# A change to a kernel

A Trainium2 kernel in raw Bass. Each change is traced through the code before it is run; then its result is given, and at the end why.

## The inputs

From the reference program:

~~~python
D_MODEL = 2048
BATCH = 1
SEQ = 256
DEPTH = 1
CHUNK = 64
EPS = 1e-6
MIX_WIDTH = D_MODEL
RET_HEAD_DIM = 128
RET_WIDTH = MIX_WIDTH // 2
RET_HEADS = RET_WIDTH // RET_HEAD_DIM
ROPE_BASE = 10000.0
SWA_HEAD_DIM = 64
SWA_WIDTH = MIX_WIDTH - RET_WIDTH
SWA_HEADS = SWA_WIDTH // SWA_HEAD_DIM
SWA_GQA_RATIO = 8
SWA_KV_HEADS = SWA_HEADS // SWA_GQA_RATIO
SWA_WINDOW = 128
WINDOW_CHUNKS = SWA_WINDOW // CHUNK
RET_COLS = 4 * RET_WIDTH
SWA_Q_COLS = SWA_HEADS * SWA_HEAD_DIM
SWA_KV_COLS = SWA_KV_HEADS * SWA_HEAD_DIM
SWA_COLS = SWA_Q_COLS + 2 * SWA_KV_COLS
IN_COLS = RET_COLS + SWA_COLS
D_FF = ((8 * D_MODEL // 3 + 255) // 256) * 256
CONV_WIDTH = 3
NEG_INF = -1e30
kernel_name = "hybrid_retention_swa_sink_convglu"
_drawn_inputs = setup_inputs
def setup_inputs(seed: int = 0) -> dict:
    key = jax.random.key(seed)
    ks = jax.random.split(key, 13)
    f32 = jnp.float32
    nrm = lambda k, shape: jax.random.normal(k, shape, f32)
    return {
        "x": nrm(ks[0], (BATCH, SEQ, D_MODEL)),
        "ln1": 1.0 + 0.02 * nrm(ks[1], (DEPTH, D_MODEL)),
        "w_in": nrm(ks[2], (DEPTH, D_MODEL, IN_COLS)) * D_MODEL ** -0.5,
        "b_swa": 0.02 * nrm(ks[3], (DEPTH, SWA_COLS)),
        "ret_gn": 1.0 + 0.02 * nrm(ks[4], (DEPTH, RET_WIDTH)),
        "sinks": nrm(ks[5], (DEPTH, SWA_HEADS)),
        "w_out": nrm(ks[6], (DEPTH, MIX_WIDTH, D_MODEL)) * MIX_WIDTH ** -0.5,
        "ln2": 1.0 + 0.02 * nrm(ks[7], (DEPTH, D_MODEL)),
        "w_ffn_in": nrm(ks[8], (DEPTH, D_MODEL, 2 * D_FF)) * D_MODEL ** -0.5,
        "conv_w": nrm(ks[9], (DEPTH, CONV_WIDTH, D_FF)) * CONV_WIDTH ** -0.5,
        "conv_b": 0.02 * nrm(ks[10], (DEPTH, D_FF)),
        "w_ffn_out": nrm(ks[11], (DEPTH, D_FF, D_MODEL)) * D_FF ** -0.5,
        "ln_f": 1.0 + 0.02 * nrm(ks[12], (D_MODEL,)),
    }
def setup_inputs(seed=0):
    import zlib
    import numpy as np
    out = dict(_drawn_inputs(seed))
    spreads = {}
    factors = {'ln1': 2.961,
     'b_swa': 12.85,
     'ret_gn': 6.66,
     'sinks': 64.0,
     'ln2': 10.507,
     'conv_b': 14.99,
     'ln_f': 8.467}
    for name, (base, spread) in spreads.items():
        noise = np.random.default_rng([zlib.crc32(name.encode()), seed]).standard_normal(out[name].shape)
        drawn = base * np.exp(spread * noise) if base else spread * noise
        out[name] = __import__('jax').numpy.asarray(drawn.astype(out[name].dtype))
    for name, factor in factors.items():
        out[name] = (out[name] * factor).astype(out[name].dtype)
    return out
~~~

## The kernel

This version passes the check below. Parts that the changes do not touch are left out, as marked.

~~~python
from contextlib import ExitStack
import numpy as np
import concourse.bass as bass
from concourse import mybir
F32 = mybir.dt.float32
F32R = mybir.dt.float32r
BF16 = mybir.dt.bfloat16
I32 = mybir.dt.int32
ALU = mybir.AluOpType
ACT = mybir.ActivationFunctionType
AX_X = mybir.AxisListType.X
P = 128
D_MODEL = 2048
SEQ = 256
TOK = SEQ // P
KT = D_MODEL // P
COLS = 512
EPS = 1e-6
CHUNK = 64
RET_HEADS = 8
RET_DIM = 128
RET_WIDTH = RET_HEADS * RET_DIM
SWA_HEADS = 16
SWA_DIM = 64
SWA_KV = 2
PAIRS = SWA_HEADS // 2
SWA_Q0 = 4 * RET_WIDTH
SWA_KV0 = SWA_Q0 + SWA_HEADS * SWA_DIM
KV_COLS = 2 * SWA_KV * SWA_DIM
WINDOW = 2 * CHUNK
D_FF = 5632
GROUPS = D_FF // COLS
FT = COLS // P
BLOCKS = D_MODEL // COLS
NEG = -1e30
ROOT_MAGIC = float(0x5F3759DF)
ROOT_STEPS = 9
LAST_STEPS = 6
WARM_UP = 10
KEEP_WARM = 3
HALVED = 2
RAW = 8
SPLIT = 4
KV_TILE = 0
Q_TILE = KV_TILE + 4
HEAD_TILE = Q_TILE + 16
OUT_TILE = HEAD_TILE + 8 * RET_HEADS
FFN_TILE = OUT_TILE + 8 * BLOCKS
GROUP_TILES = 16
DOWN_TILE = FFN_TILE + GROUP_TILES * GROUPS
FFT = D_FF // P
TILES = DOWN_TILE + 2 * FFT
PAIR_RING = 3
DOWN_PAIRS = FFT // 2
LAST_PAIR = 2 * DOWN_PAIRS - 1
S_PAIRS = list(range(3, 18, 2))
S_SLOT = {pair: i for i, pair in enumerate(S_PAIRS)}
S_SUMS = 4
X_ADDS = 6
X_OUT_AT = (20, 43)
GAIN_AT = 18
C_LN1 = 0
C_LN2 = C_LN1 + KT
C_GN = C_LN2 + KT
C_QB = C_GN + RET_HEADS
C_CB = C_QB + PAIRS
C_W01 = C_CB + D_FF // P
C_W2 = C_W01 + 2 * (D_FF // P)
N_COLS = C_W2 + D_FF // P
COL_SETS = [(C_LN1, C_LN2), (C_LN2, C_W01), (C_W01, C_W2), (C_W2, N_COLS)]
OUT_ROWS = [(0, 1), (2, 3), (4, 5), (8, 9), (10, 12), (13, 14), (6, 11), (7, 15)]
OUT_NEEDS = [6, 6, 6, 6, 6, 6, 7, 8]
Y_PARTS0 = [slice(0, 1024), slice(1024, 2048)]
Y_PARTS1 = [slice(0, 512), slice(512, 1280), slice(1280, 2048)]
LAST_BANKS = [(2, 0), (3, 0), (2, 1), (3, 1)]
OUT_ORDER = ([(0, t) for t in range(7)] + [(1, t) for t in range(7)] + [(0, 7), (1, 7)]
             + [(b, t) for b in (2, 3) for t in range(8)])
TURN_AFTER = {17: 0, 19: 1, 26: 2}
def is_seven(pair):
    return pair % DOWN_PAIRS in S_SLOT
def sevens_before(pair):
    return sum(is_seven(p) for p in range(pair))
def is_head_tile(n):
    return HEAD_TILE <= n < OUT_TILE
def landed_value(n):
    return 16 * sum(2 if is_head_tile(m) else 1 for m in range(n % RAW, n + 1, RAW))
def build(nc, x, ln1, w_in, b_swa, ret_gn, sinks, w_out, ln2, w_ffn_in, conv_w, conv_b, w_ffn_out,
# ... lines 88 to 96 left out
    with ExitStack() as ctx:
        def sb(name, shape, dt=F32, scope=ctx):
            return scope.enter_context(nc.sbuf_tensor(name, shape, dt))
        def sem(name):
            return ctx.enter_context(nc.semaphore(name))
        ident = sb("ident", [P, P])
        cols = sb("cols", [P, N_COLS])
# ... lines 104 to 109 left out
        x_res = sb("x_res", [P, TOK, D_MODEL])
# ... lines 111 to 114 left out
        def s1(name, shape, dt=F32):
            return sb(name, shape, dt, part1)
        h_both = s1("h_both", [P, KT, 2, SEQ], F32R)
        h_hi, h_lo = h_both[:, :, 0, :], h_both[:, :, 1, :]
# ... lines 119 to 127 left out
        proj = s1("proj", [P, 2, TOK, 4, P])
# ... lines 129 to 146 left out
        q_t = s1("q_t", [P, PAIRS, SEQ])
# ... lines 148 to 182 left out
        def pair_hi(r):
            return (w_hi[:, 0:2, :], w_hi[:, 2:4, :], w_hi_third[:])[r % PAIR_RING]
        def pair_lo(r):
            return (w_lo[:, 0:2, :], w_lo[:, 2:4, :], w_lo_third[:])[r % PAIR_RING]
        def pair_raw(r):
            n = (DOWN_TILE + 2 * r) % RAW
            return raw[:, n:n + 2, :]
        def part_hi(r):
            return (g_hi[:, 0], g_hi[:, 1], g_hi_third[:])[r % PAIR_RING]
        def part_lo(r):
            return (g_lo[:, 0], g_lo[:, 1], g_lo_third[:])[r % PAIR_RING]
        def g_pair(r):
            kt = 2 * (r % DOWN_PAIRS)
            return g_tok[:, kt:kt + 2, :].rearrange("p k (t n) -> p (k t) n", t=TOK)
        rstd_wide = proj[:, 1].rearrange("p t g n -> p (t g n)")[:, 0:TOK * P].rearrange("p (t n) -> p t n", t=TOK)
        squares = proj[:, 0].rearrange("p t g n -> p (t g n)")[:, 0:COLS].rearrange("p (a n) -> p a n", a=2)
        acc0, acc1, bank_s, bank_tr = (ctx.enter_context(nc.psum_tensor(name, [P, 2, COLS], F32))
                                       for name in ("acc0", "acc1", "bank_s", "bank_tr"))
        acc = [[pair[:, t, :] for t in range(TOK)] for pair in (acc0, acc1)]
        bank_s0, bank_s1, bank_t, bank_r = bank_s[:, 0, :], bank_s[:, 1, :], bank_tr[:, 0, :], bank_tr[:, 1, :]
        turn_banks = [bank_s0, bank_s1, bank_t, bank_r]
        a_banks, b_banks = (acc0, bank_s), (acc1, bank_tr)
        raw_landed = [sem(f"raw_landed{r}") for r in range(RAW)]
        hi_ready = sem("hi_ready")
        lo_ready = sem("lo_ready")
        tile_used = sem("tile_used")
        x_first_landed = sem("x_first_landed")
        kv_first_landed = sem("kv_first_landed")
        half_hi_ready = sem("half_hi_ready")
        half_lo_ready = sem("half_lo_ready")
        x_landed = [sem(f"x_landed{c}") for c in range(BLOCKS)]
        ln1_landed = sem("ln1_landed")
        ident_landed = sem("ident_landed")
        rows_landed = sem("rows_landed")
        bias_landed = sem("bias_landed")
        sink_landed = sem("sink_landed")
        rope_landed = sem("rope_landed")
        mask_landed = sem("mask_landed")
# ... lines 221 to 226 left out
        h_turned = sem("h_turned")
        h_hi_ready = sem("h_hi_ready")
        h_lo_ready = sem("h_lo_ready")
# ... lines 230 to 234 left out
        k_ready = sem("k_ready")
# ... lines 236 to 308 left out
        def _(sp):
            def free_raw(n):
                if not isinstance(n, int) or n >= RAW:
                    sp.wait_ge(lo_ready, n - RAW + 1)
            def load(n, slot, source):
                free_raw(n)
                sp.dma_start(raw[:, slot, :].rearrange("p (t n) -> p t n", n=source.shape[-1]),
                             source).then_inc(raw_landed[slot], 16)
            def load_head(n, slot, head, k):
                free_raw(n)
                for q in range(2):
                    sp.dma_start(raw[:, slot, q * COLS:(q + 1) * COLS].rearrange("p (g n) -> p g n", g=4),
                                 w_head_v[:, 2 * k + q, :, bass.ds(head * RET_DIM, RET_DIM)]
                                 ).then_inc(raw_landed[slot], 16)
            def load_kv(n):
                load(n, n % RAW, w_in_v[:, 4 * n:4 * n + 4, SWA_KV0:SWA_KV0 + KV_COLS])
            def load_q(n):
                b, k = divmod(n - Q_TILE, 8)
                load(n, n % RAW, w_in_v[:, 2 * k:2 * k + 2, SWA_Q0 + b * COLS:SWA_Q0 + (b + 1) * COLS])
            def load_out(n):
                b, t = OUT_ORDER[n - OUT_TILE]
                r0, r1 = OUT_ROWS[t]
                load(n, n % RAW, w_out_v[:, r0:r1 + 1:r1 - r0, b * COLS:(b + 1) * COLS])
            def load_up(n, slot, k, first_col):
                load(n, slot, w_ffn_in_v[:, 2 * k:2 * k + 2, bass.ds(first_col, COLS)])
            def load_down(n, slot, kt, sweep):
                load(n, slot, w_ffn_out_v[:, bass.ds(kt, 1), 2 * sweep * COLS:2 * (sweep + 1) * COLS])
            def load_down_static(m):
                n = DOWN_TILE + m - RAW
                if n >= DOWN_TILE and is_seven((n - DOWN_TILE) // 2):
                    sp.wait_ge(t_sum_ready, 4 * sevens_before((n - DOWN_TILE) // 2 + 1))
                load_down(DOWN_TILE + m, (DOWN_TILE + m) % RAW, m % FFT, m // FFT)
            def load_half(half, x_sem, kv_sem):
                own, w = slice(half * SEQ, (half + 1) * SEQ), slice(half * COLS, (half + 1) * COLS)
                sp.dma_start(x_res[:, :, own], x_v[:, :, own]).then_inc(x_sem, 16)
                sp.dma_start(raw[:, 0, w].rearrange("p (t n) -> p t n", n=KV_COLS),
                             w_in_v[:, 2 * half:2 * half + 2, SWA_KV0:SWA_KV0 + KV_COLS]).then_inc(kv_sem, 16)
            load_half(0, x_first_landed, kv_first_landed)
            load_half(1, x_landed[0], raw_landed[0])
            for c in range(1, BLOCKS):
                own = slice(c * COLS, (c + 1) * COLS)
                sp.dma_start(x_res[:, :, own], x_v[:, :, own]).then_inc(x_landed[c], 16)
                if c == 1:
                    load_kv(KV_TILE + c)
# ... lines 353 to 392 left out
        def _(pe):
            mm, turn = nc.tensor.matmul, nc.tensor.transpose
            def three_pass(out, lhs_hi, lhs_lo, rhs_hi, rhs_lo, first, last):
                mm(out, lhs_hi, rhs_hi, start=first, stop=False, skip_group_check=True)
                mm(out, lhs_hi, rhs_lo, start=False, stop=False, skip_group_check=True)
                return mm(out, lhs_lo, rhs_hi, start=False, stop=last, skip_group_check=True)
            def half_tile(t, slot, banks, act_hi, act_lo, row_blocks, first, last):
                width = 2 * COLS // len(row_blocks)
                for q, kt in enumerate(row_blocks):
                    own, w = slice(t * P, (t + 1) * P), slice(q * width, (q + 1) * width)
                    ins = three_pass(banks[t][:, 0:width], act_hi[:, kt, own], act_lo[:, kt, own],
                                     w_hi[:, slot, w], w_lo[:, slot, w],
                                     first and q == 0, last and q == len(row_blocks) - 1)
                return ins
            def tile(n, slot, banks, act_hi, act_lo, row_blocks, first, last):
                pe.wait_ge(lo_ready, n + 1)
                half_tile(0, slot, banks, act_hi, act_lo, row_blocks, first, last)
                half_tile(1, slot, banks, act_hi, act_lo, row_blocks, first, last).then_inc(tile_used, 1)
            def x_turn(g, before):
                if g >= 4:
                    pe.wait_ge(h_lo_ready, before + g - 3)
                for q in range(2):
                    for t in range(TOK):
                        c = (2 * g + q) * P
                        ins = turn(turn_banks[g % 4][:, (2 * q + t) * P:(2 * q + t + 1) * P],
                                   x_res[:, t, c:c + P], ident[:])
                ins.then_inc(h_turned, 1)
            def cols_turn(i, bank):
                c0, c1 = COL_SETS[i]
                return turn(bank[:, c0:c1], rows[0:c1 - c0, i, :], ident[0:c1 - c0, 0:c1 - c0])
            def q_turn(b):
                pe.wait_ge(q_in_sbuf, TOK * (b + 1))
                if b:
                    pe.wait_ge(q_ready, FT)
                for pair in range(4):
                    for t in range(TOK):
                        out = turn_banks[pair // 2][:, (pair % 2) * SEQ + t * P:(pair % 2) * SEQ + (t + 1) * P]
                        ins = turn(out, proj[:, b, t, pair, :], ident[:])
                    ins.then_inc(q_turned, 1)
            pe.wait_ge(zeros_ready, 1)
            for _ in range(WARM_UP):
                mm(bank_r[:], zeros[:, 0:P], zeros, start=True, stop=True)
            def kv_half(m, half):
                if half == 0:
                    pe.wait_ge(half_lo_ready, m + 1)
                else:
                    pe.wait_ge(lo_ready, m + 1)
                pe.wait_ge(h_lo_ready, 2 * m + half + 1)
                for t in range(TOK):
                    own = slice(t * P, (t + 1) * P)
                    for q in (2 * half, 2 * half + 1):
                        kt, w = 4 * m + q, slice(q * KV_COLS, (q + 1) * KV_COLS)
                        ins = three_pass(acc[1][t][:, 0:KV_COLS], h_hi[:, kt, own], h_lo[:, kt, own],
# ... lines 446 to 470 left out
            for m in range(HALVED, 4):
                pe.wait_ge(h_lo_ready, 2 * m + 2)
                tile(KV_TILE + m, m % SPLIT, acc[1], h_hi, h_lo, range(4 * m, 4 * m + 4), False, m == 3)
            pe.wait_ge(cols_ready, 2)
# ... lines 475 to 496 left out
            def swa_scores(s, j):
                for t in range(TOK):
                    for a, half in ((0, 0), (1, 1), (0, 1), (1, 0)):
                        own, rows_out = (slice(i * CHUNK, (i + 1) * CHUNK) for i in (a, half))
                        chunk = 2 * t + half
                        first_key = max(chunk - 1, 0) * CHUNK
                        ins = mm((bank_s0, bank_s1)[a][rows_out, t * WINDOW:(t + 1) * WINDOW],
                                 q_now[own, j, chunk * CHUNK:(chunk + 1) * CHUNK],
                                 k_heads[own, j, first_key:first_key + WINDOW], start=True, stop=True)
                ins.then_inc(scores_done, 1)
            def qk_turn(s):
                pe.wait_ge(rot_ready, s + 1)
                for w in range(2):
                    for t in range(TOK):
                        ins = turn(bank_t[:, w * SEQ + t * P:w * SEQ + (t + 1) * P], qk_rot[:, t, w, :], ident[:])
                ins.then_inc(qk_turned, 1)
            def ret_scores(s):
                pe.wait_ge(qk_t_ready, s + 1)
                mm(bank_r[:, 0:SEQ], qk_t[:, 1, 0:P], qk_t[:, 0, :], start=True, stop=True)
                mm(bank_r[:, SEQ:SEQ + P], qk_t[:, 1, P:SEQ], qk_t[:, 0, P:SEQ],
                   start=True, stop=True).then_inc(ret_scores_done, 1)
            def probs_turn(s):
                pe.wait_ge(probs_scaled, s + 1)
                for a in range(2):
                    turn(bank_s0[:, (2 * a) * P:(2 * a + 1) * P], probs[:, a, 0:P], ident[:])
                    ins = turn(bank_s0[:, (2 * a + 1) * P:(2 * a + 2) * P], probs[:, a, P:2 * P], ident[:])
                ins.then_inc(probs_turned, 1)
            def ret_values(s, j):
                pe.wait_ge(ret_p_ready, s * 2 + 2)
                pe.wait_ge(qk_t_ready, s + 1)
                mm(bank_t[:, 0:P], ret_p[:, 0:P], proj[:, j, 0, 2, :], start=True, stop=True)
                mm(bank_t[:, P:2 * P], ret_p[:, P:2 * P], proj[:, j, 0, 2, :], start=True, stop=False)
                mm(bank_t[:, P:2 * P], ret_p[:, 2 * P:3 * P], proj[:, j, 1, 2, :],
                   start=False, stop=True).then_inc(ret_done, 1)
# ... lines 531 to 537 left out
                def head(a, first, count):
                    return bank_r[a * SWA_DIM:(a + 1) * SWA_DIM, SEQ + first:SEQ + first + count]
# ... lines 540 to 547 left out
            def mix_turn(s, last=False):
                pe.wait_ge(ret_ready, s + 1)
                if not last:
                    pe.wait_ge(q_now_ready, s + 2)
                for t in range(TOK):
                    ins = turn(bank_r[:, t * P:(t + 1) * P], mix_tok[:, t, :], ident[:])
                ins.then_inc(mix_turned, 1)
            def attention_step(s, j, product, last=False):
                swa_scores(s, j)
                after = {1: (lambda: qk_turn(s),), 2: (lambda: ret_scores(s),),
                         4: (lambda: ret_values(s, j), lambda: probs_turn(s)),
                         7: (lambda: mix_turn(s, last), lambda: swa_values(s, j))}
                for k in range(8):
                    product(k)
                    for piece in after.get(k, ()):
                        piece()
            def head_tile(s, j, k):
                n = HEAD_TILE + 8 + 8 * j + k
                tile(s * 8 + (HEAD_TILE + 8 + k), n % SPLIT, acc[1 - j], h_hi, h_lo,
                     (2 * k, 2 * k + 1), k == 0, k == 7)
            def out_tile(n):
                b, t = OUT_ORDER[n - OUT_TILE]
                pe.wait_ge(mix_lo_ready, 2 * OUT_NEEDS[t])
                if t == 0:
                    if b < 2:
                        pe.wait_ge(head_in_sbuf, TOK * (RET_HEADS - 1 + b))
                    else:
                        pe.wait_ge(out_added, TOK * (b - 1))
                tile(n, n % SPLIT, acc[b % 2], mix_hi, mix_lo, OUT_ROWS[t], t == 0, t == 7)
            def x_turn_block(b):
                pe.wait_ge(out_added, TOK * (b + 1))
                x_turn(2 * b, KT // 2)
                x_turn(2 * b + 1, KT // 2)
            pe.wait_ge(k_ready, 2)
            pe.wait_ge(q_now_ready, 1)
            with pe.Fori(0, RET_HEADS // 2 - 1) as i:
                for j in range(2):
                    s = i * 2 + j
                    attention_step(s, j, lambda k: head_tile(s, j, k))
            attention_step(RET_HEADS - 2, 0, lambda k: head_tile(RET_HEADS - 2, 0, k))
            attention_step(RET_HEADS - 1, 1, lambda k: out_tile(OUT_TILE + k), True)
            for n in range(OUT_TILE + 8, FFN_TILE):
                out_tile(n)
                if n - OUT_TILE in TURN_AFTER:
                    x_turn_block(TURN_AFTER[n - OUT_TILE])
            def up_tile(n, slot, banks, k):
                def whole(last):
                    for q in range(2):
                        for ft in range(FT):
                            ins = mm(banks[ft // 2][:, ft % 2, :], w_hi[:, slot, q * COLS + ft * P:q * COLS + (ft + 1) * P],
                                     h_both[:, 2 * k + q, :, :].rearrange("p a n -> p (a n)"),
                                     start=k == 0 and q == 0, stop=last and q == 1, skip_group_check=True)
                    return ins
                def rest():
                    for q in range(2):
                        for ft in range(FT):
                            ins = mm(banks[ft // 2][:, ft % 2, 0:SEQ], w_lo[:, slot, q * COLS + ft * P:q * COLS + (ft + 1) * P],
                                     h_hi[:, 2 * k + q, :], start=False, stop=False, skip_group_check=True)
                    return ins
# ... lines 607 to 614 left out
            def up_group(group, n, first_slot):
                pe.wait_ge(a_sum_ready, group * 2)
                for k in range(8):
                    up_tile(n + k, (first_slot + k) % SPLIT, a_banks, k)
                pe.wait_ge(b_sum_ready, group * 2)
                for k in range(8):
                    up_tile(n + 8 + k, (first_slot + k) % SPLIT, b_banks, k)
            def down_part(r, half, t, c, banks, first, last):
                own, block = slice(c * COLS, (c + 1) * COLS), 2 * half + t
                return three_pass(banks[c][:, t, :], part_hi(r)[:, block, :], part_lo(r)[:, block, :],
                                  pair_hi(r)[:, half, own], pair_lo(r)[:, half, own], first, last)
            def eight_products(r, banks, first=False, last=False):
                pe.wait_ge(g_lo_ready, r + 1)
                for half in range(2):
                    pe.wait_ge(lo_ready, DOWN_TILE + 2 * r + (half + 1 if r < 2 else 2))
                    for t in range(TOK):
                        for c in range(2):
                            ins = down_part(r, half, t, c, banks, first and half == 0, last and half == 1)
                    ins.then_inc(tile_used, 1)
# ... lines 634 to 636 left out
                def product(out, block, rhs_hi, rhs_lo, starts, stops):
                    return three_pass(out, hi_g[:, block, :], lo_g[:, block, :], rhs_hi, rhs_lo, starts, stops)
# ... lines 639 to 648 left out
            def down_pair(r, banks, others):
                p = r % DOWN_PAIRS
                if is_seven(r):
                    seven_products(r, banks, others, p == S_PAIRS[0], p == S_PAIRS[-1])
                else:
                    eight_products(r, banks, p == 0, p == DOWN_PAIRS - 1)
            for k in range(8):
                pe.wait_ge(h_lo_ready, KT // 2 + max(k + 1, 6))
                up_tile(FFN_TILE + k, (FFN_TILE + k) % SPLIT, a_banks, k)
                if k == 2:
                    x_turn_block(3)
                if k == 6:
                    pe.wait_ge(rstd_wide_ready, 1)
                    pe.wait_ge(h_lo_ready, KT)
                    for t in range(TOK):
                        ins = turn(bank_t[:, t * P:(t + 1) * P], rstd_wide[:, t, :], ident[:])
# ... lines 665 to 693 left out
        def _(act):
            run = nc.scalar.activation
            def hi(n, turn=0, tiles=0, landings=0):
                if n >= TILES:
                    return
                act.wait_ge(raw_landed[n % RAW], turn * landings + landed_value(n))
                if n >= SPLIT:
                    act.wait_ge(tile_used, turn * tiles + (n - SPLIT + 1))
                run(w_hi[:, n % SPLIT, :], raw[:, n % RAW, :], ACT.Copy).then_inc(hi_ready, 1)
            def hi_half(m, half):
                if half == 0 and m == 0:
                    act.wait_ge(kv_first_landed, 16)
                else:
                    act.wait_ge(raw_landed[m], 16)
                own = slice(half * COLS, (half + 1) * COLS)
                run(w_hi[:, m, own], raw[:, m, own], ACT.Copy).then_inc((half_hi_ready, hi_ready)[half], 1)
            def turned_hi(g, column, count):
                act.wait_ge(h_turned, count)
                for q in range(2):
                    kt = 2 * g + q
                    ins = run(h_hi[:, kt, :], turn_banks[g % 4][:, q * SEQ:(q + 1) * SEQ], ACT.Copy,
                              scale=cols[:, column + kt:column + kt + 1])
                ins.then_inc(h_hi_ready, 1)
            def to_sbuf(parity, last_tile, ready):
                act.wait_ge(tile_used, last_tile + 1)
                for t in range(TOK):
                    run(proj[:, parity, t, :, :], acc[parity][t][:].rearrange("p (g n) -> p g n", g=4),
                        ACT.Copy, scale=rstd[:, t:t + 1]).then_inc(ready, 1)
# ... lines 722 to 733 left out
            for t in range(TOK):
                hi(SPLIT + t)
                if t:
                    act.wait_ge(sumsq_ready, t)
                run(x_squares, x_res[:, t, :], ACT.Square, accum_out=sumsq[:, t, 0:1]).then_inc(sumsq_ready, 1)
            for n in range(SPLIT + TOK, Q_TILE + 12):
                hi(n)
# ... lines 741 to 749 left out
            def tanh_gate(s, j):
                act.wait_ge(head_in_sbuf, s * TOK + TOK)
                run(gate_t[:], proj[:, j, :, 3, :], ACT.Tanh, scale=0.5).then_inc(gate_t_ready, 1)
            def exp_scores(s):
                act.wait_ge(sink_in_ready, s + 1)
                for c in range(4):
                    b, a = divmod(c, 2)
                    keys = slice(b * WINDOW, (b + 1) * WINDOW)
                    run(probs[:, a, keys], probs[:, a, keys], ACT.Exp, bias=neg_max[:, c:c + 1],
                        accum_out=p_sum[:, c:c + 1]).then_inc(probs_ready, 1)
                run(sink_e[:], sink_in[:], ACT.Exp).then_inc(probs_ready, 1)
            def norm_probs(s):
                act.wait_ge(r_denom_ready, s + 1)
                for c in range(4):
                    b, a = divmod(c, 2)
                    keys = slice(b * WINDOW, (b + 1) * WINDOW)
                    ins = run(probs[:, a, keys], probs[:, a, keys], ACT.Copy, scale=r_denom[:, c:c + 1])
                ins.then_inc(probs_scaled, 1)
            def qk_out(s):
                act.wait_ge(qk_turned, s + 1)
                run(qk_t[:], bank_t[:].rearrange("p (w n) -> p w n", w=2), ACT.Copy).then_inc(qk_t_ready, 1)
            def probs_out(s):
                act.wait_ge(probs_turned, s + 1)
                run(p_t[:], bank_s0[:].rearrange("p (a b n) -> p a b n", a=2, b=2), ACT.Copy).then_inc(p_t_ready, 1)
            def mix_out(s, pair):
                act.wait_ge(swa_done, s + 1)
                act.wait_ge(mix_turned, s + 1)
                run(mix_hi[:, bass.ds(s, 1), :], bank_r[:, 0:SEQ].rearrange("p (o n) -> p o n", o=1), ACT.Copy,
                    scale=cols[:, bass.ds(s + C_GN, 1)]).then_inc(mix_hi_ready, 1)
                run(mix_hi[:, bass.ds(pair + RET_HEADS, 1), :],
                    bank_r[:, SEQ:2 * SEQ].rearrange("p (o n) -> p o n", o=1), ACT.Copy).then_inc(mix_hi_ready, 1)
            def attention_step(s, j, pair, split, last):
                split(0)
                tanh_gate(s, j)
# ... lines 784 to 801 left out
                    attention_step(i * 2 + j, j, i + 4 * j, lambda k: hi(ahead + 8 * j + k, i, 16, 64), False)
            for s in (RET_HEADS - 2, RET_HEADS - 1):
                attention_step(s, s % 2, s // 2 + 4 * (s % 2), lambda k: hi(ahead + 8 * s + k), s == RET_HEADS - 1)
            def square_sum(b, t, added, count, before):
                act.wait_ge(added, count)
                act.wait_ge(sumsq_ready, before)
                run(squares, x_res[:, t, b * COLS:(b + 1) * COLS].rearrange("p (a n) -> p a n", a=2),
                    ACT.Square, accum_out=sumsq[:, t, b:b + 1]).then_inc(sumsq_ready, 1)
            def last_square_sum(c, t, i):
                act.wait_ge(ffn_added, i + 1)
                act.wait_ge(sumsq_ready, TOK + TOK * BLOCKS + i)
                run(last_squares[:], x_res[:, t, c * COLS:(c + 1) * COLS].rearrange("p (a n) -> p a n", a=2),
                    ACT.Square, accum_out=sumsq[:, t, c:c + 1]).then_inc(sumsq_ready, 1)
            def turned_block(b):
                for g in (2 * b, 2 * b + 1):
                    turned_hi(g, C_LN2, KT // 2 + g + 1)
            for n in range(OUT_TILE + 8, FFN_TILE):
                hi(n + SPLIT)
                b, t = OUT_ORDER[n - OUT_TILE]
                if n - OUT_TILE in TURN_AFTER:
                    turned_block(TURN_AFTER[n - OUT_TILE])
                if t == 7:
                    for t in range(TOK):
                        square_sum(b, t, out_added, TOK * b + t + 1, TOK + TOK * b + t)
            def half_copy(banks, group, half, ready):
                own = slice(2 * half, 2 * half + 2)
                if half == 0 and banks is a_banks:
                    act.wait_ge(g_ready, group * 2)
                run(sums[:, own, :], banks[half][:, :, SEQ:2 * SEQ], ACT.Copy).then_inc(ready, 1)
            def tap2(group, half):
                act.wait_ge(a_norm_ready, group * 2 + (half + 1))
                for ft in (2 * half, 2 * half + 1):
                    ins = run(conv[:, ft, :], sums[:, ft, :], ACT.Copy,
                              scale=cols[:, bass.ds(group * FT + (C_W2 + ft), 1)])
                ins.then_inc(tap2_ready, 1)
            def gelu(group, half):
                act.wait_ge(conv_ready, group * 2 + (half + 1))
                for ft in (2 * half, 2 * half + 1):
                    ins = run(conv[:, ft, :], conv[:, ft, :], ACT.Gelu,
                              bias=cols[:, bass.ds(group * FT + (C_CB + ft), 1)])
                ins.then_inc(gelu_ready, 1)
            def g_round(r):
                if r >= PAIR_RING:
                    act.wait_ge(tile_used, DOWN_TILE + 2 * (r - PAIR_RING + 1))
                if is_seven(r):
                    act.wait_ge(g_sums_ready, S_SUMS)
                ins = run(part_hi(r)[:, 0:4, :], g_pair(r), ACT.Copy)
                if is_seven(r):
                    ins = run(part_hi(r)[:, 4:7, :], g_sums[:, S_SLOT[r % DOWN_PAIRS]], ACT.Copy)
                ins.then_inc(g_hi_ready, 1)
            def hi_pair(r):
                for n in (DOWN_TILE + 2 * r, DOWN_TILE + 2 * r + 1):
                    act.wait_ge(raw_landed[n % RAW], landed_value(n))
                act.wait_ge(tile_used, DOWN_TILE + 2 * max(0, r - PAIR_RING + 1))
                k = sevens_before(r)
                if is_seven(r):
                    act.wait_ge(t_sum_ready, 4 * k + 2)
                run(pair_hi(r), pair_raw(r), ACT.Copy).then_inc(hi_ready, 2)
                if is_seven(r):
                    if k:
                        before = max(p for p in range(r) if is_seven(p))
                        act.wait_ge(tile_used, DOWN_TILE + 2 * (before + 1))
                    act.wait_ge(t_sum_ready, 4 * k + 4)
                    run(t_hi[:], t_sum[:], ACT.Copy).then_inc(t_hi_ready, 1)
            def b_copies(group, tiles_before):
                act.wait_ge(tile_used, tiles_before)
                for half in range(2):
                    half_copy(b_banks, group, half, b_copied)
            def up_group(group, n, turn, last=False):
                for k in range(GROUP_TILES):
                    if k == 0:
                        b_copies(group - 1, turn * GROUP_TILES + n)
                    if k == 8:
                        act.wait_ge(tile_used, turn * GROUP_TILES + (n + 8))
                        for half in range(2):
                            half_copy(a_banks, group, half, a_copied)
# ... lines 878 to 912 left out
            def scale_out(t, part):
                run(y_tok[:, t, part], y_tok[:, t, part], ACT.Copy, scale=rstd[:, t:t + 1]).then_inc(y_by_act, 1)
# ... lines 915 to 927 left out
        def _(dve):
            tt, ts, stt = nc.vector.tensor_tensor, nc.vector.tensor_scalar, nc.vector.scalar_tensor_tensor
            def lo(n, turn=0, tiles=0):
                if n >= TILES:
                    return
                dve.wait_ge(hi_ready, turn * tiles + (n + 1))
                tt(w_lo[:, n % SPLIT, :], raw[:, n % RAW, :], w_hi[:, n % SPLIT, :].bitcast(F32),
                   ALU.subtract).then_inc(lo_ready, 1)
            def lo_half(m, half):
                dve.wait_ge((half_hi_ready, hi_ready)[half], m + 1)
                own = slice(half * COLS, (half + 1) * COLS)
                tt(w_lo[:, m, own], raw[:, m, own], w_hi[:, m, own].bitcast(F32),
                   ALU.subtract).then_inc((half_lo_ready, lo_ready)[half], 1)
            def turned_lo(g, column, count):
                dve.wait_ge(h_hi_ready, count)
                for q in range(2):
                    kt = 2 * g + q
                    ins = stt(out=h_lo[:, kt, :], in0=turn_banks[g % 4][:, q * SEQ:(q + 1) * SEQ],
                              scalar=cols[:, column + kt:column + kt + 1], in1=h_hi[:, kt, :].bitcast(F32),
                              op0=ALU.mult, op1=ALU.subtract)
                ins.then_inc(h_lo_ready, 1)
            def inverse_root(call, value, out, last_done, own=slice(0, TOK)):
                steps = 0
                guess, less_half, product = root_y[:, own], root_h[:, own], root_t[:, own]
                def then_wait(ins):
                    nonlocal steps
                    steps += 1
                    ins.then_inc(root_step, 1)
                    dve.wait_ge(root_step, call * ROOT_STEPS + steps)
                ts(less_half, value, -0.5, None, ALU.mult)
                then_wait(ts(guess.bitcast(I32), value.bitcast(I32), -0.5, ROOT_MAGIC, ALU.mult, ALU.add))
                for newton in range(3):
                    then_wait(tt(product, guess, guess, ALU.mult))
                    then_wait(tt(product, product, less_half, ALU.mult))
                    if newton < 2:
                        then_wait(stt(out=guess, in0=product, scalar=1.5, in1=guess, op0=ALU.add, op1=ALU.mult))
                assert steps == ROOT_STEPS
                stt(out=out, in0=product, scalar=1.5, in1=guess, op0=ALU.add, op1=ALU.mult).then_inc(last_done, 1)
            def last_inverse_rms(t, before, count, which):
                own = slice(t, t + 1)
                guess, less_half, product = root_y[:, own], root_h[:, own], root_t[:, own]
                dve.wait_ge(sumsq_ready, before)
                nc.vector.reduce_sum(sq_sum[:, own], sumsq[:, own, 0:BLOCKS - 1], AX_X).then_inc(sq_sum_ready, 1)
                dve.wait_ge(sq_sum_ready, which - 1)
                ts(sq_sum[:, own], sq_sum[:, own], 1.0 / D_MODEL, EPS, ALU.mult, ALU.add).then_inc(rest_ready, 1)
                dve.wait_ge(rest_ready, t + 1)
                dve.wait_ge(sumsq_ready, count)
# ... lines 975 to 989 left out
                stt(out=rstd[:, own], in0=product, scalar=1.5, in1=guess, op0=ALU.add, op1=ALU.mult
                    ).then_inc(rstd_ready, 1)
            def inverse_rms(squares_counted, which, own=slice(0, TOK)):
                dve.wait_ge(sumsq_ready, squares_counted)
                if which == 1:
                    sums = sumsq[:, :, 0]
                else:
                    nc.vector.reduce_sum(sq_sum[:, own], sumsq[:, own, :], AX_X).then_inc(sq_sum_ready, 1)
                    dve.wait_ge(sq_sum_ready, which - 1)
                    sums = sq_sum[:, own]
                ts(meansq[:, own], sums, 1.0 / D_MODEL, EPS, ALU.mult, ALU.add).then_inc(meansq_ready, 1)
                dve.wait_ge(meansq_ready, which)
                inverse_root(0 if which == 1 else RET_HEADS + which - 1, meansq[:, own], rstd[:, own], rstd_ready, own)
            def cols_out(bank, c0, c1, which):
                dve.wait_ge(cols_turned, which)
                nc.vector.tensor_copy(cols[:, c0:c1], bank[:, c0:c1]).then_inc(cols_ready, 1)
            nc.vector.memset(zeros, 0.0).then_inc(zeros_ready, 1)
            cols_out(acc[0][0], C_LN1, C_LN2, 1)
# ... lines 1008 to 1029 left out
            dve.wait_ge(kv_ready, TOK)
            for d in range(2):
                nc.vector.tensor_copy(k_dup[:, :, :, d, :],
                                      kv_tok[:, :, 0:SWA_KV * SWA_DIM].rearrange("p t (v d) -> p t v d", v=SWA_KV)
                                      ).then_inc(k_dup_ready, 1)
            for n in range(8, 11):
                lo(n)
            dve.wait_ge(k_turned, 1)
            for half in range(2):
                own = slice(64 * half, 64 * half + 64)
                nc.vector.tensor_copy(k_heads[own, :, :],
                                      bank_r[own, :].rearrange("p (v n) -> p v n", v=SWA_KV)).then_inc(k_ready, 1)
            def q_out(b):
                for pair in range(4 * b, 4 * b + 4):
                    dve.wait_ge(q_turned, 4 * b + 4)
                    c = pair % 2 * SEQ
                    ts(q_t[:, pair, :], turn_banks[pair % 4 // 2][:, c:c + SEQ],
                       cols[:, C_QB + pair:C_QB + pair + 1], SWA_DIM ** -0.5, ALU.add, ALU.mult).then_inc(q_ready, 1)
            for n in range(11, 18):
                lo(n)
            q_out(0)
            for n in range(18, 26):
                lo(n)
            q_out(1)
            dve.wait_ge(sink_landed, 16)
            ts(neg_sink[:], neg_sink[:], -1.0, None, ALU.mult).then_inc(neg_sink_ready, 1)
            for n in range(26, HEAD_TILE + 12):
                lo(n)
            dve.wait_ge(neg_sink_ready, 1)
            dve.wait_ge(gain_ready, 1)
            dve.wait_ge(mask_landed, 16)
            dve.wait_ge(rope_landed, 16)
            dve.wait_ge(decay_landed, 16)
            def mask_scores(s):
                dve.wait_ge(scores_done, s + 1)
                for a, bank in enumerate((bank_s0, bank_s1)):
                    tt(probs[:, a, :], bank[:, 0:TOK * WINDOW], mask[:], ALU.add).then_inc(masked, 1)
            def score_max(s, pair):
                dve.wait_ge(masked, s * 2 + 2)
                for b, keys in enumerate((slice(0, WINDOW), slice(WINDOW, 2 * WINDOW))):
                    nc.vector.reduce_max(row_max[:, 2 * b:2 * b + 2], probs[:, :, keys], AX_X).then_inc(row_max_ready, 1)
                sinks2 = neg_sink[:, bass.ds(pair * 2, 2)].unsqueeze(1).broadcast_to([P, TOK, 2])
                dve.wait_ge(row_max_ready, s * 2 + 2)
                stt(out=neg_max[:].rearrange("p (b a) -> p b a", b=TOK),
                    in0=row_max[:].rearrange("p (b a) -> p b a", b=TOK), scalar=-1.0, in1=sinks2,
                    op0=ALU.mult, op1=ALU.min).then_inc(neg_max_ready, 1)
                dve.wait_ge(neg_max_ready, s + 1)
                tt(sink_in[:].rearrange("p (b a) -> p b a", b=TOK),
                   neg_max[:].rearrange("p (b a) -> p b a", b=TOK), sinks2, ALU.subtract).then_inc(sink_in_ready, 1)
            def rotate(s, j):
                dve.wait_ge(head_in_sbuf, s * TOK + TOK)
                tt(rot_a[:], proj[:, j, :, 0:2, :],
                   rope[:, :, 0:1, :].broadcast_to([P, TOK, 2, P]), ALU.mult).then_inc(rot_a_ready, 1)
                dve.wait_ge(rot_a_ready, s + 1)
                dve.wait_ge(rot_b_ready, s * 4 + 4)
                tt(qk_rot[:], rot_a[:], rot_b[:], ALU.add).then_inc(rot_ready, 1)
            def swish(s, j):
                dve.wait_ge(gate_t_ready, s + 1)
                stt(out=gate[:], in0=gate_t[:], scalar=1.0, in1=proj[:, j, :, 3, :],
                    op0=ALU.add, op1=ALU.mult).then_inc(gate_ready, 1)
            def denominators(s):
                dve.wait_ge(probs_ready, s * 5 + 5)
                tt(denom[:], p_sum[:], sink_e[:], ALU.add).then_inc(denom_ready, 1)
                dve.wait_ge(denom_ready, s + 1)
                nc.vector.reciprocal(r_denom[:], denom[:]).then_inc(r_denom_ready, 1)
            def decay_scores(s):
                dve.wait_ge(ret_scores_done, s + 1)
                tt(ret_p[:, 0:2 * P].unsqueeze(1), bank_r[:, 0:2 * P].unsqueeze(1), decay[:, bass.ds(s, 1), :],
                   ALU.mult).then_inc(ret_p_ready, 1)
                tt(ret_p[:, 2 * P:3 * P].unsqueeze(1), bank_r[:, 2 * P:3 * P].unsqueeze(1),
                   decay[:, bass.ds(s, 1), 0:P], ALU.mult).then_inc(ret_p_ready, 1)
            def group_norm(s, split):
# ... lines 1102 to 1108 left out
                dve.wait_ge(o_mv_ready, s * 2 + 2)
                ts(o_var[:], o_mv[:, :, 1], EPS, None, ALU.add).then_inc(o_var_ready, 1)
                dve.wait_ge(o_var_ready, s + 1)
                inverse_root(s + 1, o_var[:], o_rstd[:], o_rstd_ready)
                dve.wait_ge(o_rstd_ready, s + 1)
                for t in range(TOK):
                    ts(o_norm[:, t, :], bank_t[:, t * P:(t + 1) * P], o_mv[:, t, 0:1], o_rstd[:, t:t + 1],
                       ALU.subtract, ALU.mult).then_inc(o_norm_ready, 1)
            def mix_out(s, pair):
                dve.wait_ge(mix_hi_ready, s * 2 + 2)
                own, other = bass.ds(s, 1), bass.ds(pair + RET_HEADS, 1)
                stt(out=mix_lo[:, own, :], in0=bank_r[:, 0:SEQ].unsqueeze(1), scalar=cols[:, bass.ds(s + C_GN, 1)],
                    in1=mix_hi[:, own, :].bitcast(F32), op0=ALU.mult, op1=ALU.subtract).then_inc(mix_lo_ready, 1)
                tt(mix_lo[:, other, :], bank_r[:, SEQ:2 * SEQ].unsqueeze(1), mix_hi[:, other, :].bitcast(F32),
                   ALU.subtract).then_inc(mix_lo_ready, 1)
            def attention_step(s, j, pair, split):
                rotate(s, j)
                mask_scores(s)
# ... lines 1127 to 1137 left out
                split(7)
                mix_out(s, pair)
            ahead = HEAD_TILE + 8 + SPLIT
            with dve.Fori(0, RET_HEADS // 2 - 1) as i:
                for j in range(2):
                    attention_step(i * 2 + j, j, i + 4 * j, lambda k: lo(ahead + 8 * j + k, i, 16))
            for s in (RET_HEADS - 2, RET_HEADS - 1):
                attention_step(s, s % 2, s // 2 + 4 * (s % 2), lambda k: lo(ahead + 8 * s + k))
            def add_block(b, last_tile, banks, added):
                dve.wait_ge(tile_used, last_tile + 1)
                for t in range(TOK):
                    own = x_res[:, t, b * COLS:(b + 1) * COLS]
                    tt(own, own, banks[t][:], ALU.add).then_inc(added, 1)
            def turned_block(b):
                for g in (2 * b, 2 * b + 1):
                    turned_lo(g, C_LN2, KT // 2 + g + 1)
            for n in range(OUT_TILE + 8, FFN_TILE):
                b, t = OUT_ORDER[n - OUT_TILE]
                if t == 7:
                    add_block(b, n, acc[b % 2], out_added)
                lo(n + SPLIT)
                if n - OUT_TILE in TURN_AFTER:
                    turned_block(TURN_AFTER[n - OUT_TILE])
            def sum_a(group, half):
                own = slice(2 * half, 2 * half + 2)
                dve.wait_ge(a_copied, group * 2 + (half + 1))
                tt(sums[:, own, :], a_banks[half][:, :, 0:SEQ], sums[:, own, :], ALU.add).then_inc(a_sum_ready, 1)
                dve.wait_ge(a_sum_ready, group * 2 + (half + 1))
                tt(sums[:, own, :], sums[:, own, :], rstd_row[:].unsqueeze(1).broadcast_to([P, 2, SEQ]),
                   ALU.mult).then_inc(a_norm_ready, 1)
            def taps(group, half):
# ... lines 1169 to 1180 left out
            def gate_b(group, half):
                own = slice(2 * half, 2 * half + 2)
                dve.wait_ge(b_copied, group * 2 + (half + 1))
                tt(sums[:, own, :], b_banks[half][:, :, 0:SEQ], sums[:, own, :], ALU.add).then_inc(b_sum_ready, 1)
                dve.wait_ge(b_sum_ready, group * 2 + (half + 1))
                dve.wait_ge(gate_ready2, group * 2 + (half + 1))
                tt(g_tok[:, bass.ds(group * FT + 2 * half, 2), :], sums[:, own, :], conv[:, own, :],
                   ALU.mult).then_inc(g_ready, 1)
            def g_rest(r):
                dve.wait_ge(g_hi_ready, r + 1)
                ins = tt(part_lo(r)[:, 0:4, :], g_pair(r), part_hi(r)[:, 0:4, :].bitcast(F32), ALU.subtract)
                if is_seven(r):
                    ins = tt(part_lo(r)[:, 4:7, :], g_sums[:, S_SLOT[r % DOWN_PAIRS]],
                             part_hi(r)[:, 4:7, :].bitcast(F32), ALU.subtract)
                ins.then_inc(g_lo_ready, 1)
            def token_sums(k):
# ... lines 1197 to 1208 left out
                tt(out, in0, in1, op).then_inc(g_sums_ready, 1)
            def up_group(group, n, turn, last=False):
                for k in range(GROUP_TILES):
                    if k < 2:
# ... lines 1213 to 1261 left out
            def lo_pair(r):
                dve.wait_ge(hi_ready, DOWN_TILE + 2 * r + 2)
                tt(pair_lo(r), pair_raw(r), pair_hi(r).bitcast(F32), ALU.subtract).then_inc(lo_ready, 2)
                if is_seven(r):
                    dve.wait_ge(t_hi_ready, sevens_before(r) + 1)
                    tt(t_lo[:], t_sum[:], t_hi[:].bitcast(F32), ALU.subtract).then_inc(t_lo_ready, 1)
# ... lines 1268 to 1274 left out
                def wide(ap):
                    return ap.unsqueeze(1).broadcast_to([P, 2, COLS])
# ... lines 1277 to 1287 left out
            def add_out(c, t, banks):
                own = x_res[:, t, c * COLS:(c + 1) * COLS]
                tt(own, own, banks[c % 2][:, t, :], ALU.add).then_inc(ffn_added, 1)
            def times_gain(c, t, count):
                own = slice(c * COLS, (c + 1) * COLS)
                dve.wait_ge(ffn_added, count)
                tt(y_tok[:, t, own], x_res[:, t, own], lnf_row[:, own], ALU.mult).then_inc(scaled, 1)
# ... lines 1295 to 1324 left out
            def query_copy(j, pair):
                nc.gpsimd.tensor_copy(q_now[:, j, :].unsqueeze(1), q_t[:, bass.ds(pair, 1), :]).then_inc(q_now_ready, 1)
# ... lines 1327 to 1363 left out
            def scale_gate(group):
                for half in range(2):
                    own = slice(2 * half, 2 * half + 2)
                    pool.wait_ge(gelu_ready, group * 2 + (half + 1))
                    nc.gpsimd.tensor_tensor(conv[:, own, :], conv[:, own, :],
                                            rstd_row[:].unsqueeze(1).broadcast_to([P, 2, SEQ]),
                                            ALU.mult).then_inc(gate_ready2, 1)
# ... lines 1371 to 1374 left out
    half = RET_DIM // 2
# ... lines 1376 to 1388 left out
    return (np.eye(P, dtype=np.float32), rope.astype(np.float32), mask.astype(np.float32),
            np.ascontiguousarray(decay.transpose(1, 0, 2)).astype(np.float32))
_INS = ["x", "ln1", "w_in", "b_swa", "ret_gn", "sinks", "w_out", "ln2", "w_ffn_in", "conv_w", "conv_b",
        "w_ffn_out", "ln_f"]
def kernel(**inputs):
# ... lines 1394 to 1399 left out
    args = [nc.dram_tensor(name, a.shape, mybir.dt.from_np(a.dtype), kind="ExternalInput").ap()
            for name, a in arrays.items()]
    out = nc.dram_tensor("out_y", (1, SEQ, D_MODEL), F32, kind="ExternalOutput").ap()
# ... lines 1403 to 1406 left out
~~~

## The check

Each version is built for the chip and then run in the instruction-level simulator with its race detector on. The run must end, and the outputs must be finite and agree with the reference within bounds. A version can fail by a data race, a semaphore race, a deadlock, NaN or inf, wrong values, a read of memory that it has not written, or a refusal by the build. The simulator fills memory that was never written with NaN and refuses most reads of bytes that still belong to an earlier tile.

## Change 1, to the kernel above

~~~diff
--- before.py
+++ after.py
@@ -196,12 +196,17 @@
             return g_tok[:, kt:kt + 2, :].rearrange("p k (t n) -> p (k t) n", t=TOK)
         rstd_wide = proj[:, 1].rearrange("p t g n -> p (t g n)")[:, 0:TOK * P].rearrange("p (t n) -> p t n", t=TOK)
         squares = proj[:, 0].rearrange("p t g n -> p (t g n)")[:, 0:COLS].rearrange("p (a n) -> p a n", a=2)
-        acc0, acc1, bank_s, bank_tr = (ctx.enter_context(nc.psum_tensor(name, [P, 2, COLS], F32))
-                                       for name in ("acc0", "acc1", "bank_s", "bank_tr"))
+        acc0, acc1 = (ctx.enter_context(nc.psum_tensor(name, [P, 2, COLS], F32)) for name in ("acc0", "acc1"))
+        four_banks = ctx.enter_context(nc.psum_tensor("four_banks", [P, 2 * TOK, COLS], F32))
+        bank_s, bank_tr = four_banks[:, 0:2, :], four_banks[:, 2:4, :]
         acc = [[pair[:, t, :] for t in range(TOK)] for pair in (acc0, acc1)]
         bank_s0, bank_s1, bank_t, bank_r = bank_s[:, 0, :], bank_s[:, 1, :], bank_tr[:, 0, :], bank_tr[:, 1, :]
         turn_banks = [bank_s0, bank_s1, bank_t, bank_r]
         a_banks, b_banks = (acc0, bank_s), (acc1, bank_tr)
+        def turned_halves(slot):
+            return four_banks[:, :, slot * CHUNK:(slot + 1) * CHUNK]
+        def by_halves(row):
+            return row.rearrange("p (h n) -> p h n", n=CHUNK)
         raw_landed = [sem(f"raw_landed{r}") for r in range(RAW)]
         hi_ready = sem("hi_ready")
         lo_ready = sem("lo_ready")
@@ -408,6 +413,17 @@
                 pe.wait_ge(lo_ready, n + 1)
                 half_tile(0, slot, banks, act_hi, act_lo, row_blocks, first, last)
                 half_tile(1, slot, banks, act_hi, act_lo, row_blocks, first, last).then_inc(tile_used, 1)
+            def turn_halves(slot, t, source):
+                for r in range(2):
+                    half = slice(r * CHUNK, (r + 1) * CHUNK)
+                    ins = turn(four_banks[:, 2 * t + r, slot * CHUNK:(slot + 1) * CHUNK], source[half, :], ident[half, half])
+                return ins
+            def h_turn(g):
+                pe.wait_ge(h_lo_ready, KT // 2 + g - g % 2)
+                for kt in (2 * g, 2 * g + 1):
+                    for t in range(TOK):
+                        ins = turn_halves(kt % 8, t, x_res[:, t, kt * P:(kt + 1) * P])
+                ins.then_inc(h_turned, 1)
             def x_turn(g, before):
                 if g >= 4:
                     pe.wait_ge(h_lo_ready, before + g - 3)
@@ -424,10 +440,10 @@
                 pe.wait_ge(q_in_sbuf, TOK * (b + 1))
                 if b:
                     pe.wait_ge(q_ready, FT)
+                pe.wait_ge(k_ready, 2)
                 for pair in range(4):
                     for t in range(TOK):
-                        out = turn_banks[pair // 2][:, (pair % 2) * SEQ + t * P:(pair % 2) * SEQ + (t + 1) * P]
-                        ins = turn(out, proj[:, b, t, pair, :], ident[:])
+                        ins = turn_halves(pair, t, proj[:, b, t, pair, :])
                     ins.then_inc(q_turned, 1)
             pe.wait_ge(zeros_ready, 1)
             for _ in range(WARM_UP):
@@ -576,8 +592,11 @@
                 tile(n, n % SPLIT, acc[b % 2], mix_hi, mix_lo, OUT_ROWS[t], t == 0, t == 7)
             def x_turn_block(b):
                 pe.wait_ge(out_added, TOK * (b + 1))
-                x_turn(2 * b, KT // 2)
-                x_turn(2 * b + 1, KT // 2)
+                for g in (2 * b, 2 * b + 1):
+                    if b < BLOCKS - 1:
+                        h_turn(g)
+                    else:
+                        x_turn(g, KT // 2)
             pe.wait_ge(k_ready, 2)
             pe.wait_ge(q_now_ready, 1)
             with pe.Fori(0, RET_HEADS // 2 - 1) as i:
@@ -814,7 +833,14 @@
                     ACT.Square, accum_out=sumsq[:, t, c:c + 1]).then_inc(sumsq_ready, 1)
             def turned_block(b):
                 for g in (2 * b, 2 * b + 1):
-                    turned_hi(g, C_LN2, KT // 2 + g + 1)
+                    if b == BLOCKS - 1:
+                        turned_hi(g, C_LN2, KT // 2 + g + 1)
+                        continue
+                    act.wait_ge(h_turned, KT // 2 + 2 * b + 2)
+                    for kt in (2 * g, 2 * g + 1):
+                        ins = run(by_halves(h_hi[:, kt, :]), turned_halves(kt % 8), ACT.Copy,
+                                  scale=cols[:, C_LN2 + kt:C_LN2 + kt + 1])
+                    ins.then_inc(h_hi_ready, 1)
             for n in range(OUT_TILE + 8, FFN_TILE):
                 hi(n + SPLIT)
                 b, t = OUT_ORDER[n - OUT_TILE]
@@ -1042,8 +1068,7 @@
             def q_out(b):
                 for pair in range(4 * b, 4 * b + 4):
                     dve.wait_ge(q_turned, 4 * b + 4)
-                    c = pair % 2 * SEQ
-                    ts(q_t[:, pair, :], turn_banks[pair % 4 // 2][:, c:c + SEQ],
+                    ts(by_halves(q_t[:, pair, :]), turned_halves(pair % 4),
                        cols[:, C_QB + pair:C_QB + pair + 1], SWA_DIM ** -0.5, ALU.add, ALU.mult).then_inc(q_ready, 1)
             for n in range(11, 18):
                 lo(n)
@@ -1150,7 +1175,15 @@
                     tt(own, own, banks[t][:], ALU.add).then_inc(added, 1)
             def turned_block(b):
                 for g in (2 * b, 2 * b + 1):
-                    turned_lo(g, C_LN2, KT // 2 + g + 1)
+                    if b == BLOCKS - 1:
+                        turned_lo(g, C_LN2, KT // 2 + g + 1)
+                        continue
+                    dve.wait_ge(h_hi_ready, KT // 2 + 2 * b + 2)
+                    for kt in (2 * g, 2 * g + 1):
+                        ins = stt(out=by_halves(h_lo[:, kt, :]), in0=turned_halves(kt % 8),
+                                  scalar=cols[:, C_LN2 + kt:C_LN2 + kt + 1],
+                                  in1=by_halves(h_hi[:, kt, :].bitcast(F32)), op0=ALU.mult, op1=ALU.subtract)
+                    ins.then_inc(h_lo_ready, 1)
             for n in range(OUT_TILE + 8, FFN_TILE):
                 b, t = OUT_ORDER[n - OUT_TILE]
                 if t == 7:
~~~

### Trace

1. The diff, in order.
 - PSUM allocation: `bank_s` and `bank_tr` become slices of one tensor `four_banks` [128, 4, 512]. `turned_halves(slot)` views 64 columns in each of its four banks; `by_halves` views a 256 row as 4 x 64.
 - PE helpers: `turn_halves` makes two 64-row transposes, and `h_turn(g)` uses slots `kt % 8`, `h_lo_ready`, `h_turned`.
 - `q_turn`: adds `pe.wait_ge(k_ready, 2)` and uses slots 0..3 across four banks.
 - `x_turn_block`: `h_turn` for b 0..2, `x_turn` for b 3.
 - ACT `turned_block`: waits for whole blocks, reads all four banks.
 - DVE `q_out` and `turned_block`: the same layout.

2. Space and names. `acc0` and `acc1` take 4 KiB per partition each, and `four_banks` takes 4 x 512 x 4 = 8192 bytes. The total is 16 KiB, exactly PSUM, as with four 4 KiB tensors. `bank_s` is now an access pattern instead of a tensor; its printed uses, among them `banks[ft // 2][:, ft % 2, :]`, `banks[half][:, :, SEQ:2 * SEQ]` and `banks[c][:, t, :]`, are plain indexing that returns the same banks. Each `bank_*` name keeps its own 2 KiB bank.

3. Does the split layout put tokens back in order? `turn(four_banks[:, 2 * t + r, ...], source[half, :], ident[half, half])` takes in [64, 128], identity [64, 64], and gives out [128, 64]. Tokens t*128 + r*64 onward land in bank h = 2t + r. `by_halves` gives h = 0..3 at token 64h. For t=1, r=0: bank 2, tokens 128..191. The mapping agrees. Slot 7 ends at column 512, the bank's end. For r = 1 data and identity both start at partition 64, so the diagonal block is a true identity and the row tile agrees on both operands.

4. Can the two row tiles collide in a bank? The Trainium skill's PSUM page says that TensorE writes from different row tiles of one tiling mode into one bank and quadrant at once raise an error. r=0 reaches banks 0 and 2 only, r=1 banks 1 and 3 only. The next user after `q_turn(1)`, `swa_scores`, writes `(bank_s0, bank_s1)[a]` from row half a: half 0 to bank 0, half 1 to bank 1, the same parity. No bank sees both row tiles. The semaphore sits on the last transpose; the TensorE page states that matmuls finish in program order, so it covers the earlier ones.

5. `q_turn(0)` now also writes `bank_t` and `bank_r`. Who was reading them? DVE copies `bank_r[own, :]` into `k_heads` with `.then_inc(k_ready, 1)` twice; the new wait for 2 covers both. Earlier DVE reads of turned x precede those copies on DVE's FIFO, and the ACT reads precede them through `h_hi_ready`.
 Could the wait deadlock? `q_turn(0)` needs `q_in_sbuf` 2, which `to_sbuf` gives after the last b=0 query tile, tile 11 (`Q_TILE` = 4). PE's tile 11 needs `lo_ready` 12, and DVE issues `lo(11)` after the `k_heads` copies. So the k transpose necessarily came earlier, and `k_ready` reaches 2 independently of `q_turn(0)`. The PE call sequence itself is left out (475 to 496), but this dependency fixes what matters here.

6. Query readout. `q_out(0)` waits for `q_turned` 4 before every pair, so PE has finished all four pairs before DVE reads all four banks. `q_turn(1)` waits for `q_ready` 4, that is, after all four reads. `q_out(1)` waits for 8. Next writers: `lo(26)` and `lo(27)` follow `q_out(1)` on DVE, and the first head's last tile 27 needs `lo_ready` 28 before attention writes scores. This closes the newly used `bank_t` and `bank_r` too, since `qk_turn` comes later still. No printed line writes these banks between the turn and the readout.

7. Block 0 in the output phase. It formerly touched banks s0 and s1 only; are t and r free now? It follows output tile 17. Output tile 14 is (0, 7), with `OUT_NEEDS[7]` = 8, so PE has waited for `mix_lo_ready` 16, which the DVE `mix_out` of s=7 raises after reading `bank_r`. The `bank_t` normalization reads come before the mix transpose that `mix_out` consumes. ACT's `mix_out` precedes DVE's through `mix_hi_ready`. All four banks are free.

8. Trips of `h_turn`: wait 8 + g - g%2.
 - g=0,1: wait 8, slots 0..3. `h_turned` goes to 9, 10. ACT waits for 8+0+2 = 10, so it starts after both groups. DVE waits for `h_hi_ready` 10, after all ACT reads; then `h_lo_ready` goes to 10.
 - g=2,3: wait 10, slots 4..7, `h_turned` 12. ACT and DVE wait for 12.
 - g=4,5: wait 12, slots 0..3 again, counts 14.
 Is PE ever writing a bank while ACT or DVE reads four banks? Within a block readers wait for both groups; between blocks PE waits for both DVE groups. ACT and DVE are serial as well, since ACT's next block needs `h_turned` that PE gives only after DVE. Columns that differ within a bank are thus safe too.

9. Does the stronger wait stop a pipeline? After tile 19, PE waits for `h_lo_ready` 10. ACT reaches block 0 at its index 17 after `hi(21)`, which needs tile 17 used. DVE does `lo(21)` and then block 0. Neither needs PE beyond `h_turn(1)`; PE's tiles 18 and 19 have their `lo` already. At index 26, `out_added` 6 comes from index 23 and `h_lo_ready` 12 from index 19. No cycle.

10. Block 3 uses `x_turn(6, 8)` and `x_turn(7, 8)`, whose waits are 11 and 12. Block 2 now fills `bank_t` and `bank_r` and is read until 14: is that a race? The FFN loop's `pe.wait_ge(h_lo_ready, KT // 2 + max(k + 1, 6))` is 14 already at k=0, and `x_turn_block(3)` comes after k=2. The suspicion closes. The same 14 covers `bank_s`, which `a_banks` starts accumulating into at k=0. Block 3 stays in banks t and r and so does not clear bits in or overwrite the open `bank_s` groups; its readers take only t and r. Their counts 15 and 16 follow 14 exactly.

11. Operands. ACT and DVE read PSUM as [128, 4, 64] fp32; the Trainium skill's advanced-details page says one instruction may read several banks. The DVE `stt` has one PSUM tensor input and one SBUF input. Outputs are SBUF with equal [128, 4, 64] shapes. `h_both[kt]` is written at the same point in program order as before, and the scale columns `C_LN2 + kt` and `C_QB + pair` are unchanged.

12. Weighing. Every new bank use is ordered by a printed count, and the layout agrees on both sides. The riskiest access is `x_turn(6)` overwriting `bank_t` after block 2, closed by the FFN loop's wait for 14; next is `q_turn(0)` in `bank_r`, closed by `k_ready` 2. What remains open is the unprinted PE sequence around the query stage and the builder's view of a half-row transpose. The forecast is that the version passes.

Verdict before the run: it passes the check (chance of passing: 88 in 100).

### Result

The version passed the check. It also gave the right result on a Trainium2 chip.

## Why change 1 passed

A near version failed with a data race:

~~~text
PsumBankConflict: PSUM bank conflict (core 0): Activation READ(four_banks) and the earlier PE WRITE(four_banks) both use PSUM bank 4, partitions 0-31, and nothing orders them: the earlier instruction is PE instruction #1602 and engine Activation is only synchronized with PE instructions through #1597.
Prior Instruction I-2096 :  PE Matmult out=[dt.float32@four_banks_set+192:[[2048, 128], [1, 64]]] in=[dt.float32@ident_set:[[128, 64], [1, 64]], dt.float32@x_res_set+384:[[4096, 64], [1, 128]]] start_tensor_calc=True stop_tensor_calc=True is_transpose=True tile_size=(64, 128) tile_position=(0, 0) 
[cut]
~~~

From that version to this one:

~~~diff
--- before.py
+++ after.py
@@ -420,5 +420,5 @@
                 return ins
             def h_turn(g):
-                pe.wait_ge(h_lo_ready, KT // 2 + max(g - 3, 0))
+                pe.wait_ge(h_lo_ready, KT // 2 + g - g % 2)
                 for kt in (2 * g, 2 * g + 1):
                     for t in range(TOK):
@@ -837,5 +837,5 @@
                         turned_hi(g, C_LN2, KT // 2 + g + 1)
                         continue
-                    act.wait_ge(h_turned, KT // 2 + g + 1)
+                    act.wait_ge(h_turned, KT // 2 + 2 * b + 2)
                     for kt in (2 * g, 2 * g + 1):
                         ins = run(by_halves(h_hi[:, kt, :]), turned_halves(kt % 8), ACT.Copy,
@@ -1179,5 +1179,5 @@
                         turned_lo(g, C_LN2, KT // 2 + g + 1)
                         continue
-                    dve.wait_ge(h_hi_ready, KT // 2 + g + 1)
+                    dve.wait_ge(h_hi_ready, KT // 2 + 2 * b + 2)
                     for kt in (2 * g, 2 * g + 1):
                         ins = stt(out=by_halves(h_lo[:, kt, :]), in0=turned_halves(kt % 8),
~~~

Each tile turned by `h_turn` now spans all four banks of `four_banks`, so two such groups with different columns still share banks. The rule, stated by the message and the Trainium skill's PSUM page, is that two engines need an order per bank and quadrant, whatever the columns.

In the near version ACT waited for `KT // 2 + g + 1`, which is 9 at g=0, while PE's g=1 waited only for `h_lo_ready` 8. The named PE write is at column 192 (slot 3), from `x_res` offset 384, partitions 0-63: g=1, kt=3, t=0, r=0, the first bank of `four_banks`. ACT was synchronized only through PE #1597, short of #1602. The reader is likely group 0's copy.

Here ACT and DVE wait for 10, 12 and 14, and PE for `KT // 2 + g - g % 2`, which is 8, 10 and 12. Writes, ACT reads and DVE reads of a block therefore take turns. The DVE wait also stops its group 0 reads from meeting ACT's group 1 reads; that pair is not in the message. In the kernel before the change, `turn_banks[g % 4]` gave neighbouring groups separate banks, so waits per group sufficed. The chip run was right too.

The trace in hindsight. The forecast was right. Step 8 decided it: it recounted the block waits and asked whether readers of four banks could meet a PE write, concluding that the block-wise order also makes different columns of one bank safe. Step 12 calls `x_turn(6)` the riskiest access; the near version's message points to the hazard within a block that step 8 had closed. Steps 4 to 6 lean partly on left-out lines: the PE sequence around the query stage, the calls that raise `q_in_sbuf`, and `swa_values`. The result settles the two doubts left in step 12: the builder took the half-row transposes, and the unprinted order did not deadlock or race in the simulator. The right chip result supports the layout on hardware.

To carry over. When a PSUM layout is changed so that one group's data spans several banks, recheck every wait counted per group: it must cover all groups that share those banks, between writer and readers and between the two readers, even where the columns differ.
